# A change to a kernel

A Trainium2 kernel in raw Bass. Each change is traced through the code before it is run; then its result is given, and at the end why.

## The inputs

From the reference program:

~~~python
D_MODEL = 1024
BATCH = 1
SEQ = 1024
DEPTH = 1
CHUNK = 64
HEAD_DIM = 64
RWKV_HEADS = 8
D_RWKV = RWKV_HEADS * HEAD_DIM
SB_HEADS = 8
D_SB = SB_HEADS * HEAD_DIM
DECAY_LORA = 64
AAA_LORA = 64
GATE_LORA = 128
D_FF = 4 * D_MODEL
Q_BLOCK = 128
DEEPNORM_ALPHA = (2.0 * DEPTH) ** 0.25
DEEPNORM_BETA = (8.0 * DEPTH) ** -0.25
LN_EPS = 1e-5
ADALN_EPS = 1e-6
GN_EPS = 64e-5
RW_SIZES = (D_RWKV, D_RWKV, D_RWKV, DECAY_LORA, AAA_LORA, GATE_LORA)
REST_SIZES = (D_SB, D_SB, D_SB, D_MODEL, D_MODEL)
D_SHIFT = sum(RW_SIZES)
D_IN = D_SHIFT + sum(REST_SIZES)
kernel_name = 'rwkv7_stickbreaking_hybrid_deepnorm_adaln'
_drawn_inputs = setup_inputs
def setup_inputs(seed: int = 0) -> dict:
    key = jax.random.key(seed)
    ks = jax.random.split(key, 28)
    nrm = lambda i, shape, s: jax.random.normal(ks[i], shape, jnp.float32) * s
    L = DEPTH
    beta = DEEPNORM_BETA
    col_scale = jnp.concatenate([
        jnp.ones((2 * D_RWKV,), jnp.float32), jnp.full((D_RWKV,), beta, jnp.float32),
        jnp.ones((DECAY_LORA + AAA_LORA + GATE_LORA + 2 * D_SB,), jnp.float32),
        jnp.full((D_SB,), beta, jnp.float32), jnp.ones((2 * D_MODEL,), jnp.float32)])
    return {
        'x': nrm(0, (BATCH, SEQ, D_MODEL), 1.0),
        'c': nrm(1, (BATCH, D_MODEL), 1.0),
        'w_ada': nrm(2, (L, D_MODEL, 6 * D_MODEL), D_MODEL ** -0.5),
        'b_ada': nrm(3, (L, 6 * D_MODEL), 0.02),
        'w_in': nrm(4, (L, D_MODEL, D_IN), D_MODEL ** -0.5) * col_scale,
        'mu_shift': jax.random.uniform(ks[5], (L, D_SHIFT), jnp.float32),
        'rw_w0': jax.random.uniform(ks[6], (L, D_RWKV), jnp.float32, -6.0, 1.0),
        'rw_w2': nrm(7, (L, DECAY_LORA, D_RWKV), 0.1 * DECAY_LORA ** -0.5),
        'rw_a0': nrm(8, (L, D_RWKV), 0.5),
        'rw_a2': nrm(9, (L, AAA_LORA, D_RWKV), 0.5 * AAA_LORA ** -0.5),
        'rw_g2': nrm(10, (L, GATE_LORA, D_RWKV), GATE_LORA ** -0.5),
        'rw_kk': 0.85 + nrm(11, (L, D_RWKV), 0.05),
        'rw_ka': 1.0 + nrm(12, (L, D_RWKV), 0.05),
        'rw_rk': nrm(13, (L, RWKV_HEADS, HEAD_DIM), 0.1),
        'rw_gn_g': 1.0 + nrm(14, (L, D_RWKV), 0.05),
        'rw_gn_b': nrm(15, (L, D_RWKV), 0.02),
        'w_branch_a': nrm(16, (L, D_RWKV, D_MODEL), beta * D_RWKV ** -0.5),
        'w_branch_b': nrm(17, (L, D_SB, D_MODEL), beta * D_SB ** -0.5),
        'w_out': nrm(18, (L, D_MODEL, D_MODEL), beta * D_MODEL ** -0.5),
        'ln1_g': 1.0 + nrm(19, (L, D_MODEL), 0.05),
        'ln1_b': nrm(20, (L, D_MODEL), 0.02),
        'w_ff1': nrm(21, (L, D_MODEL, D_FF), beta * D_MODEL ** -0.5),
        'b_ff1': nrm(22, (L, D_FF), 0.02),
        'w_ff2': nrm(23, (L, D_FF, D_MODEL), beta * D_FF ** -0.5),
        'b_ff2': nrm(24, (L, D_MODEL), 0.02),
        'ln2_g': 1.0 + nrm(25, (L, D_MODEL), 0.05),
        'ln2_b': nrm(26, (L, D_MODEL), 0.02),
    }
def setup_inputs(seed=0):
    import zlib
    import numpy as np
    out = dict(_drawn_inputs(seed))
    spreads = {}
    factors = {'b_ada': 5.811,
     'rw_w2': 8.0,
     'rw_a0': 5.136,
     'rw_a2': 4.366,
     'rw_kk': 5.751,
     'rw_ka': 5.86,
     'rw_rk': 2.719,
     'rw_gn_g': 22.148,
     'rw_gn_b': 61.392,
     'ln1_b': 2.959,
     'b_ff1': 8.0,
     'b_ff2': 5.849,
     'ln2_b': 2.806}
    for name, (base, spread) in spreads.items():
        noise = np.random.default_rng([zlib.crc32(name.encode()), seed]).standard_normal(out[name].shape)
        drawn = base * np.exp(spread * noise) if base else spread * noise
        out[name] = __import__('jax').numpy.asarray(drawn.astype(out[name].dtype))
    for name, factor in factors.items():
        out[name] = (out[name] * factor).astype(out[name].dtype)
    return out
~~~

## The kernel

This version passes the check below. Parts that the changes do not touch are left out, as marked.

~~~python
from contextlib import ExitStack
import numpy as np
import concourse.bass as bass
from concourse import mybir
F32 = mybir.dt.float32
BF16 = mybir.dt.bfloat16
ALU = mybir.AluOpType
ACT = mybir.ActivationFunctionType
ds = bass.ds
P = 128
SEQ = 1024
D = 1024
KT = D // P
TT = SEQ // P
HALF = 512
DR = 512
PAIRS = DR // P
# ... lines 18 to 39 left out
for _name, _n in (("mu", NSH), ("w0", 8 * PAIRS), ("bff1", DFF // P), ("bada", 6 * KT)):
# ... lines 41 to 68 left out
def credit(eng, sems):
    for s in sems:
        eng.sem_inc(s, 1)
# ... lines 72 to 84 left out
def turns(eng, n, prologue, turn, epilogue):
# ... lines 86 to 88 left out
    with eng.Fori(1, n - 1) as p:
# ... lines 90 to 96 left out
def weight_buffers(es, nc, tag, units):
    return [[es.enter_context(nc.sbuf_tensor(f"{tag}_{n}{u}", [P, KT, P], d)) for u in range(units)]
            for n, d in (("stage", F32), ("whi", BF16), ("wlo", BF16))]
def first_weights(nc, tag, buffers, source):
    stage, hi, lo = buffers
    s_in, s_hi, s_lo = ([nc.alloc_semaphore(f"{tag}_first_{n}{u}") for u in range(len(stage))] for n in ("in", "hi", "lo"))
    def load(sp):
        for u in range(len(stage)):
            for dst, src in source(u, 0):
                sp.dma_start(stage[u][:, dst, :], src).then_inc(s_in[u], 16)
    def split_hi(act, u):
        act.wait_ge(s_in[u], 16 * len(source(u, 0)))
        act.activation(hi[u][:], stage[u][:], ACT.Copy).then_inc(s_hi[u], 1)
    def cut_lo(eng, u):
        eng.wait_ge(s_hi[u], 1)
        eng.tensor_tensor(lo[u][:], stage[u][:], hi[u][:], ALU.subtract).then_inc(s_lo[u], 1)
    def ready(pe, u):
        pe.wait_ge(s_lo[u], 1)
    return load, split_hi, cut_lo, ready
def split_stream(es, nc, tag, count, units, source, w_used, buffers=None, done=None):
    stage, hi, lo = buffers or weight_buffers(es, nc, tag, units)
# ... lines 118 to 122 left out
    def load_step(sp, i):
        col = i * P if isinstance(i, int) else sp.snap(i * P)
        for u in range(units):
            for w in {0: (0,), 1: range(1, units)}.get(u, ()):
                sp.wait_ge(lo_ready[w], i + 1)
            parts = source(u, col)
            for dst, src in parts:
                sp.dma_start(stage[u][:, dst, :], src).then_inc(loaded[u], 16)
    def load(sp):
        with sp.Fori(done, count) as i:
            load_step(sp, i)
    st = Net()
    def split_hi(act, i, u):
        act.wait_ge(loaded[u], (i + (1 - done)) * (16 * len(source(u, 0))))
        act.wait_ge(w_used[u], i + 1)
        act.activation(hi[u][:], stage[u][:], ACT.Copy).then_inc(hi_ready[u], 1)
    def cut_lo(pool, i, u):
        pool.wait_ge(hi_ready[u], i + (1 - done))
        pool.tensor_tensor(lo[u][:], stage[u][:], hi[u][:], ALU.subtract).then_inc(lo_ready[u], 1)
    def split_lo(pool, first=True):
        if first:
            credit(pool, st.free)
        with pool.Fori(0, count) as i:
            for u in range(units):
                cut_lo(pool, i, u)
    st.stage, st.hi, st.lo, st.loaded, st.hi_ready, st.lo_ready = stage, hi, lo, loaded, hi_ready, lo_ready
    st.load_step, st.free = load_step, lo_ready * (1 + done)
    st.load, st.split_hi, st.split_lo, st.cut_lo = load, split_hi, split_lo, cut_lo
# ... lines 151 to 153 left out
    for x, (kt, slot) in enumerate(zip(kts, slots)):
# ... lines 155 to 164 left out
def phase_start(nc, g, a):
    with ExitStack() as es:
        sb = lambda n, s, d=F32: es.enter_context(nc.sbuf_tensor(n, s, d))
        psum = lambda n, w=HALF: es.enter_context(nc.psum_tensor(n, [P, w], F32))
        sem = lambda n: nc.alloc_semaphore(n)
        rows, crows = sb("rows", [P, P]), sb("crows", [KT, P])
        s_in, s_tr, s_zero, s_one, s_cols, s_tab = (sem(f"par_{n}") for n in "in tr zero one cols tab".split())
# ... lines 172 to 176 left out
        s_const, s_c = sem("par_const"), sem("par_c")
# ... lines 178 to 187 left out
        ada_ps = [psum(f"ada_ps{u}") for u in range(2)]
        HK = KT // 2
        s_wada = [[sem(f"ada_in{n}_{half}") for half in range(2)] for n in range(BY_PE)]
        s_rows, s_copy, s_reset = (sem(f"ada_{n}") for n in "rows copy reset".split())
        s_sum, s_wlate = ([sem(f"ada_{n}{u}") for u in range(2)] for n in "sum wlate".split())
        s_sig, s_sil, s_ada, s_late, s_lstep, s_lsum, s_lada = (sem(f"ada_{n}") for n in "sig sil ada late lstep lsum lada".split())
        s_din = [sem(f"dense_in{d}") for d in range(2)]
        s_dhi, s_dlo, s_th = (sem(f"dense_{n}") for n in "hi lo th".split())
        s_low, s_lhalf, s_lraw, s_lshift = (sem(f"last_{n}") for n in "low half raw shift".split())
# ... lines 197 to 205 left out
        s_x = [sem(f"h_x{t}") for t in range(TT)]
        s_st, s_mv, s_sd, s_rs, s_xn, s_turn, s_hf, s_hi, s_lo0, s_lo1 = (
            sem(f"h_{n}") for n in "st mv sd rs xn turn hf hi lo0 lo1".split())
        pieces = [(kt, h) for kt in range(KT) for h in range(2)]
        NH = len(pieces)
        w_used, s_raw, s_shift = ([sem(f"zs_{n}{u}") for u in range(2)] for n in "used raw shift".split())
        s_pad, s_diff = sem("zs_pad"), sem("zs_diff")
        raw = [sb(f"zs_rawt{u}", [P, SEQ + 1]) for u in range(2)]
        diff = sb("zs_dift", [P, SEQ])
        ps = [psum(f"zs_ps{u}", SEQ) for u in range(2)]
        h_ps = [psum(f"h_ps{u}")[:] for u in range(2)]
# ... lines 217 to 219 left out
        ws = split_stream(
            es, nc, "zs", steps, 2, lambda u, i: [(slice(0, KT), w[:, :, START_TILES[i // P][u] * P:START_TILES[i // P][u] * P + P])], w_used)
        block = es.enter_context(nc.Block())
        @block.sync
        def _(sp):
# ... lines 225 to 239 left out
            for y, name in enumerate(PAIR_ROWS):
                sp.dma_start(rows[at8 + y:at8 + 8 * PAIRS:8, :], pair_vecs[name].rearrange("(t p) -> t p", p=P)).then_inc(s_in, 16)
            ws.load_step(sp, 0)
# ... lines 243 to 254 left out
            ws.load_step(sp, 1)
# ... lines 256 to 261 left out
            ws.load_step(sp, 2)
            late(2)
            ws.load_step(sp, 3)
# ... lines 265 to 269 left out
        def _(pe):
# ... lines 271 to 302 left out
            def first_kt(u, kt):
                pe.wait_ge(s_lo0, kt + 1)
                pe.wait_ge(s_lo1, kt + 1)
                for y, (w_, h_) in enumerate(((ws.hi[u], g.a_hi), (ws.hi[u], g.a_lo), (ws.lo[u], g.a_hi))):
# ... lines 307 to 311 left out
            credit(pe, w_used)
# ... lines 313 to 347 left out
            last.then_inc(w_used[0], 1)
# ... lines 349 to 351 left out
            last.then_inc(w_used[1], 1)
# ... lines 353 to 360 left out
            for i in range(1, steps):
                for u in range(2):
                    pe.wait_ge(ws.lo_ready[u], i + 2)
                    pe.wait_ge(s_raw[u], i + 1)
                    if (i, u) == (steps - 1, 1):
                        for h in range(2):
                            for n in range(3 * KT):
                                w_, h_ = ((ws.hi[u], g.a_hi), (ws.hi[u], g.a_lo), (ws.lo[u], g.a_hi))[n % 3]
# ... lines 369 to 371 left out
                    else:
                        gemm_rows(pe, ps[u], ws.hi[u], ws.lo[u], g.a_hi, g.a_lo, range(KT), range(KT)).then_inc(w_used[u], 1)
# ... lines 374 to 379 left out
        def _(act):
            act.wait_ge(s_tr, 1)
            act.activation(csig[:], ps[0][:, P:P + KT], ACT.Sigmoid).then_inc(s_sig, 1)
# ... lines 383 to 392 left out
            credit(act, s_raw)
# ... lines 394 to 414 left out
            for i in range(steps):
                for u in range(2):
# ... lines 417 to 422 left out
                    act.wait_ge(w_used[u], i + 2)
                    act.wait_ge(s_shift[u], i + 1)
                    act.activation(raw[u][:, 1:SEQ + 1], ps[u][:], ACT.Copy).then_inc(s_raw[u], 1)
# ... lines 426 to 434 left out
                if i == 1:
                    act.activation(g.z[0:LORA_W, NSH - 2, :], g.z[0:LORA_W, NSH - 2, :], ACT.Tanh).then_inc(s_th, 1)
                    act.activation(g.z[:, NSH - 1, :], g.z[:, NSH - 1, :], ACT.Sigmoid).then_inc(s_th, 1)
        @block.vector
        def _(dve):
            dve.memset(rows[:], 0.0).then_inc(s_zero, 1)
            dve.memset(g.ones[:], 1.0).then_inc(s_one, 1)
            credit(dve, s_shift)
# ... lines 443 to 473 left out
            for t in range(TT):
                if t == 1:
                    dve.wait_ge(s_sig, 1)
# ... lines 477 to 490 left out
            dve.tensor_scalar(g.cols[:, at8 + 7:at8 + 8 * PAIRS:8], g.cols[:, ka:at8 + 8 * PAIRS:8], -1.0, 1.0, ALU.mult, ALU.add).then_inc(s_tab, 1)
            def low(n):
# ... lines 493 to 495 left out
                dve.tensor_tensor(g.a_lo[:, kt, at], hf[n % NB][:], g.a_hi[:, kt, at], ALU.subtract).then_inc(s_lo1, 1)
            for n in range(NH):
# ... lines 498 to 502 left out
                dve.tensor_copy(g.a_hi[:, kt, h * HALF:(h + 1) * HALF], hf[n % NB][:]).then_inc(s_hi, 1)
# ... lines 504 to 506 left out
            def shift(i, u):
# ... lines 508 to 510 left out
                dve.tensor_tensor(diff[:], raw[u][:, 0:SEQ], raw[u][:, 1:SEQ + 1], ALU.subtract).then_inc(s_diff, 1)
                dve.wait_ge(s_diff, 2 * i + u + 1)
                dve.scalar_tensor_tensor(g.z[:, tile, :], diff[:], g.cols[:, mu + tile:mu + tile + 1], raw[u][:, 1:SEQ + 1],
# ... lines 514 to 544 left out
        def _(pool):
            credit(pool, ws.lo_ready)
            ws.cut_lo(pool, 0, 0)
            for n in range(0, NH, 2):
# ... lines 549 to 551 left out
                pool.tensor_tensor(g.a_lo[:, kt, at], hf[n % NB][:], g.a_hi[:, kt, at], ALU.subtract).then_inc(s_lo0, 1)
# ... lines 553 to 573 left out
def value_weights(g):
    stage = [g.z[:, at, :].rearrange("p (k n) -> p k n", n=DR) for at in V_STAGE]
    hi, lo = (g.z[:, at:at + 2, :].rearrange("p a n -> p (a n)").bitcast(BF16).rearrange("p (k n) -> p k n", n=DR) for at in (4, 8))
    return stage, hi, lo
# ... lines 578 to 585 left out
def merge_source(a):
    w, wa, wb = (t[0].rearrange("(k p) n -> p k n", p=P) for t in (a["w_in"], a["w_branch_a"], a["w_branch_b"]))
    def source(u, i):
        if u < 2:
            return [(slice(0, KT), w[:, :, ds(i + (COL_GA, COL_GB)[u], P)])]
        return [(slice(0, PAIRS), wa[:, :, ds(i, P)]), (slice(PAIRS, KT), wb[:, :, ds(i, P)])]
    return source
def values(g):
    return [c[:, PAIRS:KT, :].rearrange("p a n -> p (a n)").bitcast(F32).rearrange("p (a n) -> p a n", a=PAIRS)
            for c in (g.c_hi, g.c_lo)]
def phase_stick(nc, g, a):
    with ExitStack() as es:
        sem = lambda n: nc.alloc_semaphore(n)
        flat = lambda t: t.rearrange("p a n -> p (a n)")
        v = values(g)
        vd = [flat(g.z[:, 10 + 2 * h:12 + 2 * h, :]).rearrange("p (a n) -> p a n", a=PAIRS) for h in range(2)]
        spare = [flat(t[:]).bitcast(F32).rearrange("p (a n) -> p a n", n=SEQ) for t in (g.b_hi, g.b_lo)]
        second = es.enter_context(nc.sbuf_tensor("sb_qk", [P, 2, SEQ], F32))
        o32, ahead = (es.enter_context(nc.sbuf_tensor(f"sb_{n}", [P, SEQ], F32)) for n in ("o32", "ahead"))
        qk = [[g.z[:, at, :] for at in FIRST_PAIR], [second[:, u, :] for u in range(2)]]
        rest = [g.z[:, at, :] for at in (4, 5, 8, 9)]
        attT = [[spare[par][:, e, :].rearrange("p (a n) -> p a n", n=P) for e in range(2)] for par in range(2)]
        prod = [spare[b // 2][:, 2 + b % 2, :] for b in range(4)]
        psum = lambda n, w: es.enter_context(nc.psum_tensor(n, [P, w], F32))
        zps = [psum(f"z_ps{e}", SEQ) for e in range(2)]
        trps = [psum(f"tr_ps{b}", HALF) for b in range(2)]
        ops, gps = psum("o_ps", HALF), psum("g_ps", HALF)
        w_used = [sem(f"sb_used{u}") for u in range(2)]
        s_zero, s_vs, s_dv, s_vd, s_half, s_qk, s_z, s_sig, s_scan, s_tr, s_pv, s_o, s_ohi, s_olo = (
            sem(f"sb_{n}") for n in "zero vs dv vd half qk z sig scan tr pv o ohi olo".split())
        s_tre = [sem(f"sb_tre{b}") for b in range(2)]
        LAST = TT - 1
        NS = PAIRS * TT
        s_late = sem("sb_late")
        ENDS = ({LAST: ((0, SEQ),)}, {LAST: ((0, HALF),)})
        EVEN = P - 16
        halves = [(1, 0), (0, 0), (1, 1), (0, 1)]
        groups = [(i, e, k0, min(k0 + 4, i + 1)) for i in range(TT) for e in range(2) for k0 in range(0, i + 1, 4)]
        NG = len(groups)
        assert NG % 2 == 0
# ... lines 626 to 632 stand in the diff
            sp.dma_start(vd[1][1:EVEN + 1], v[1][0:EVEN]).then_inc(s_vs, 16)
            sp.dma_start(vd[1][EVEN + 1:P], v[1][EVEN:P - 1]).then_inc(s_vs, 16)
            sp.dma_start(vd[1][0:1, :, P:HALF], v[1][P - 1:P, :, 0:HALF - P]).then_inc(s_vs, 16)
            sp.dma_start(vd[1][0:1, :, 0:P], g.reset[0:1, :].rearrange("p (a n) -> p a n", n=P)).then_inc(s_vs, 16)
            ws.load(sp)
            load_next(sp)
        @block.gpsimd
        def _(pool):
            credit(pool, ws.free)
            def output(p, t1=SEQ):
                pool.wait_ge(s_ohi, p + 1)
                pool.tensor_tensor(g.c_lo[:, p + PAIRS, 0:t1], o32[:, 0:t1], g.c_hi[:, p + PAIRS, 0:t1], ALU.subtract).then_inc(s_olo, 1)
            for p in range(PAIRS):
                if p:
                    output(p - 1)
                if p + 2 < PAIRS:
                    for u in (1, 0):
                        ws.cut_lo(pool, p + 2, u)
            for u in range(3):
                cut_next(pool, u)
            output(PAIRS - 1, HALF)
        @block.vector
        def _(dve):
            dve.memset(ahead[:, 0:SEQ - P], 0.0).then_inc(s_zero, 1)
            dve.tensor_copy(ahead[:, SEQ - P:SEQ], g.tile("ahead")).then_inc(s_zero, 1)
            dve.wait_ge(s_zero, 2)
            for n in range(NS):
                nk = (n % TT + 1) * P
                for e in range(2):
                    b = 2 * (n % 2) + e
                    dve.wait_ge(s_sig, 2 * n + e + 1)
# ... lines 664 to 666 left out
                    masked = ahead[:, SEQ - nk:SEQ][:, ::-1]
# ... lines 668 to 673 left out
            at = slice(HALF, SEQ)
            dve.wait_ge(s_o, NS)
# ... lines 676 to 679 left out
        def _(pe):
            credit(pe, w_used * 2 + [s_half] * 2)
            def project(p, x, c0, c1, out):
                u, h = halves[x]
                if c0 == 0:
                    if h == 0:
                        pe.wait_ge(ws.lo_ready[u], p + 2)
                    if p:
                        pe.wait_ge(s_qk, p * 4 + x)
                for kt in range(c0, c1):
                    for y, (w_part, a_part) in enumerate(((ws.hi[u], g.a_hi), (ws.hi[u], g.a_lo), (ws.lo[u], g.a_hi))):
                        mm = pe.matmul(out, w_part[:, kt, :], a_part[:, kt, h * HALF:(h + 1) * HALF], start=(kt == 0 and y == 0),
                                       stop=(kt == KT - 1 and y == 2))
                if c1 == KT:
                    mm.then_inc(s_half if h == 0 else w_used[u], 1)
            def scores(n):
# ... lines 696 to 698 left out
                if n:
                    pe.wait_ge(s_sig, 2 * n)
                if i == 0:
                    pe.wait_ge(s_qk, p * 4 + 2)
                if i == HALF // P:
                    pe.wait_ge(s_qk, p * 4 + 4)
                for b in range(0, nk, HALF):
                    b1 = min(nk, b + HALF)
                    for e in range(2):
                        rows = slice(HD * e, HD * e + HD)
                        last = pe.matmul(zps[e][:, b:b1], q[rows, i * P:(i + 1) * P], k[rows, b:b1], start=True, stop=True)
                        if b1 == nk:
                            last.then_inc(s_z, 1)
            def turn(n, e):
                p, i = n // TT, n % TT
                pe.wait_ge(s_scan, 2 * n + e + 1)
                for x in of_unit[i, e]:
                    _, _, k0, k1 = groups[x]
# ... lines 717 to 722 left out
            def outputs(n, part):
                p, i = n // TT, n % TT
                mid = (i + 2) // 2
                if part == 0:
# ... lines 727 to 732 left out
                        pe.wait_ge(s_o, n)
                for kt in (range(0, mid), range(mid, i + 1))[part]:
                    of = vd if kt == i else v
                    for e in range(2):
                        at = kt % 4 * P + HD * e
                        last = pe.matmul(ops[HD * e:HD * e + HD, n % 4 * P:(n % 4 + 1) * P], of[kt // 4][:, p, at:at + HD],
# ... lines 739 to 749 stand in the diff
                    turn(n, e)
                    if n:
# ... lines 752 to 757 stand in the diff
                nk = (n % TT + 1) * P
                for e in range(2):
                    act.wait_ge(s_z, 2 * n + e + 1)
                    if n >= 2:
                        act.wait_ge(s_scan, 2 * (n - 2) + e + 1)
                    act.activation(rest[2 * (n % 2) + e][:, 0:nk], zps[e][:, 0:nk], ACT.Sigmoid, scale=-HD ** -0.5).then_inc(s_sig, 1)
            def projected(p, x, src):
                u, h = halves[x]
                if h == 0:
                    act.wait_ge(s_half, p * 2 + x + 1)
                else:
                    act.wait_ge(w_used[u], p + 2)
                act.activation(qk[p % 2][u][:, h * HALF:(h + 1) * HALF], src, ACT.Copy).then_inc(s_qk, 1)
            def evacuated(n):
                p, i = n // TT, n % TT
                for e in range(2):
                    for x in of_unit[i, e]:
                        _, _, k0, k1 = groups[x]
# ... lines 776 to 780 left out
            def output(n):
# ... lines 782 to 785 left out
                act.activation(o32[:, i * P:(i + 1) * P], ops[:, n % 4 * P:(n % 4 + 1) * P], ACT.Copy).then_inc(s_o, 1)
                for t0, t1 in ENDS[p + 1 == PAIRS].get(i, ()):
                    act.wait_ge(s_o, n + 1)
                    act.activation(g.c_hi[:, p + PAIRS, t0:t1], o32[:, t0:t1], ACT.Copy).then_inc(s_ohi, 1)
            credit(act, [s_qk] * 4)
            breaks(0)
            for n in range(NS):
                p, i = n // TT, n % TT
                if n + 1 < NS:
                    breaks(n + 1)
                if p + 1 < PAIRS and i % 2:
                    projected(p + 1, i // 2, gps[:])
                evacuated(n)
                if n:
                    output(n - 1)
                if p + 2 < PAIRS and i >= 6:
                    ws.split_hi(act, p + 2, (1, 0)[i - 6])
                if p + 1 == PAIRS and i < 3:
                    split_next(act, i)
            output(NS - 1)
def phase_recurrence(nc, g, a):
    with ExitStack() as es:
        sb = lambda n, s=(P, HALF): es.enter_context(nc.sbuf_tensor(f"rec_{n}", list(s), F32))
        bank = lambda n: es.enter_context(nc.psum_tensor(f"rw_{n}", [P, HALF], F32))
        NB, NT, NC, B = 8, 4, 8, 32
        TURNS = 2 * PAIRS
# ... lines 812 to 821 left out
        W, mk = ([c[:, at:at + 2, :].rearrange("p a n -> p (a n)").bitcast(F32).rearrange("p (b x n) -> p b x n", x=2, n=CH)
                  for at in (PAIRS, PAIRS + 2)] for c in (g.c_hi, g.c_lo))
# ... lines 824 to 846 left out
        v = values(g)
        load_next, split_next, cut_next, _ = first_weights(nc, "sb", qk_buffers(g), lambda u, i: qk_source(a)(u, P))
        vd, EVEN = g.z[:, 10:12, :].rearrange("p a n -> p (a n)").rearrange("p (a n) -> p a n", a=PAIRS), P - 16
        block = es.enter_context(nc.Block())
# ... lines 851 to 870 left out
        def _(sp):
# ... lines 872 to 898 left out
            load_next(sp)
# ... lines 900 to 908 left out
        def _(pool):
# ... lines 910 to 925 left out
                pool.tensor_tensor(kt_[:], k2[:], eN[:], ALU.mult).then_inc(s["KT"], 1)
# ... lines 927 to 934 left out
            for t in range(TURNS):
# ... lines 936 to 940 left out
                if t >= TURNS - 2:
                    for kt in range((t - TURNS + 2) * PAIRS, (t - TURNS + 3) * PAIRS):
# ... lines 943 to 948 left out
            for u in range(2):
                cut_next(pool, u)
        @block.scalar
        def _(act):
# ... lines 953 to 988 left out
            def decay_rate(n):
# ... lines 990 to 993 left out
                act.activation(sg[:], TL[:], ACT.Sigmoid, bias=col(n, W0)).then_inc(s["sg"], 1)
            def learning_rate(n):
# ... lines 996 to 1000 left out
                act.activation(av[:], BC[:], ACT.Sigmoid, bias=col(n, A0)).then_inc(s["a"], 1)
# ... lines 1002 to 1053 left out
            def value_weight(kt):
# ... lines 1055 to 1057 left out
                if kt == PAIRS:
                    act.wait_ge(s["du"], UNITS)
                act.activation(v_hi[:, kt, :], v_stage[kt // 2][:, kt % 2, :], ACT.Copy).then_inc(s["vhi"], 1)
            def turn(t):
# ... lines 1062 to 1076 left out
                if t == TURNS - 1:
                    value_weight(PAIRS)
# ... lines 1079 to 1082 left out
                if t == TURNS - 1:
                    value_weight(PAIRS + 1)
                correction(t, 3)
                if t == TURNS - 1:
                    value_weight(PAIRS + 2)
                natural(t, "bn", W[f][:, :, 1, :].rearrange("p (e j) n -> p j e n", e=2), q4(BA).rearrange("p j (e n) -> p j e n", e=2))
                natural(t, "an", rhs[:, :, 0:HD].rearrange("p (e j) n -> p j e n", e=2), q4(BB).rearrange("p j (e n) -> p j e n", e=2))
                if t == TURNS - 1:
                    value_weight(PAIRS + 3)
# ... lines 1092 to 1145 left out
            split_next(act, 0)
            value(6)
            split_next(act, 1)
            value(7)
        @block.vector
        def _(dve):
# ... lines 1152 to 1400 left out
        def _(pe):
# ... lines 1402 to 1406 left out
            def dense(u, first, end):
# ... lines 1408 to 1410 left out
                if first == 0:
# ... lines 1412 to 1417 left out
                _, hi, lo = dense_w[d]
                for x in range(first, end):
                    kt, (w_part, a_part) = x // 3, ((hi, g.a_hi), (hi, g.a_lo), (lo, g.a_hi))[x % 3]
# ... lines 1421 to 1442 left out
            def spread(dst, small, done):
                for j in range(NT):
                    for e in range(2):
                        last = pe.matmul(dst[heads[e], j * P:(j + 1) * P], small[:, 2 * j + e:2 * j + e + 1].to_broadcast([P, HD]), ident,
                                         start=True, stop=True)
                last.then_inc(s[done], 1)
# ... lines 1449 to 1486 left out
            def deviations(ll):
# ... lines 1488 to 1492 left out
                spread(TL, ri, "rb")
            def gate(ll):
# ... lines 1495 to 1571 left out
            def turn(t):
# ... lines 1573 to 1630 left out
                gate(lll)
# ... lines 1632 to 1692 left out
            steps[1] += [lambda: gate(end - 2)]
# ... lines 1694 to 1697 left out
            steps[9] = [lambda: outputs(end), lambda: gate(end - 1)]
# ... lines 1699 to 1702 left out
            steps[17] = [lambda: gate(end)]
            pe.wait_ge(s["vlo"], KT)
            for tt in range(TT):
# ... lines 1706 to 1710 left out
                for third in range(3):
                    for step in steps.get(3 * tt + third, ()):
                        step()
                    for n in range(KT * third, KT * third + KT):
                        kt, (act_part, w_part) = n // 3, ((g.a_hi, v_hi), (g.a_hi, v_lo), (g.a_lo, v_hi))[n % 3]
# ... lines 1716 to 1718 left out
def gate_rows(es, nc, g, ps):
    diag = [es.enter_context(nc.sbuf_tensor(f"gr_diag{u}", [P, CPH, P], F32)) for u in range(2)]
    s_diag, s_mm, s_row = (nc.alloc_semaphore(f"gr_{n}") for n in "diag mm row".split())
    jobs = [(g.g1, "g1", 0), (g.g1, "g1", 1), (g.g2, "g2", 0), (g.g2, "g2", 1)]
    def diagonals(dve):
        for x, (_, name, h) in enumerate(jobs):
# ... lines 1725 to 1729 left out
    def spread(pe, part):
        for x in part:
            pe.wait_ge(s_diag, x + 1)
            if x >= 2:
                pe.wait_ge(s_row, x - 1)
            pe.matmul(ps[:, x % 2 * HALF:(x % 2 + 1) * HALF], g.ones[:], diag[x % 2][:].rearrange("p a n -> p (a n)"), start=True, stop=True).then_inc(s_mm, 1)
    def store(act, part):
        for x in part:
            dst, _, h = jobs[x]
            act.wait_ge(s_mm, x + 1)
            act.activation(dst[:, h * HALF:(h + 1) * HALF], ps[:, x % 2 * HALF:(x % 2 + 1) * HALF], ACT.Copy).then_inc(s_row, 1)
    return diagonals, spread, store, (s_row, len(jobs))
def phase_merge(nc, g, a):
    with ExitStack() as es:
        sb = lambda n, s, d=F32: es.enter_context(nc.sbuf_tensor(f"mg_{n}", s, d))
        sem = lambda n: nc.alloc_semaphore(f"mgs_{n}")
        w_used = [sem(f"used{u}") for u in range(3)]
# ... lines 1747 to 1753 stand in the diff
        diagonals, spread, store, (s_row, rows) = gate_rows(es, nc, g, ps[3])
        ws = split_stream(es, nc, "mg", KT, 3, merge_source(a), w_used, g.merge_buffers)
# ... lines 1756 to 1763 stand in the diff
            def finish(i):
                pool.wait_ge(s_hi, i + 1)
                pool.tensor_tensor(g.b_lo[:, ds(i, 1), :].rearrange("p a n -> p (a n)"), m[:],
                                   g.b_hi[:, ds(i, 1), :].rearrange("p a n -> p (a n)"), ALU.subtract).then_inc(s_lo, 1)
            def turn(i):
                for u in range(3):
                    ws.cut_lo(pool, i + 1, u)
                finish(i)
            with pool.Fori(0, MID) as i:
                turn(i)
            for kt in range(EARLY_OUT, KT):
                pool.wait_ge(s_ohi, kt - EARLY_OUT + 1)
                pool.tensor_tensor(g.wo[1][:, kt - EARLY_OUT, :], g.x1[:, kt, :], g.wo[0][:, kt - EARLY_OUT, :], ALU.subtract).then_inc(s_olo, 1)
            with pool.Fori(MID, KT - 1) as i:
                turn(i)
            for kt in range(EARLY_OUT):
                pool.wait_ge(s_ohi, KT - EARLY_OUT + kt + 1)
# ... lines 1781 to 1798 stand in the diff
            step(0, True)
            with pe.Fori(1, KT - 1) as i:
                step(i, False)
            i = KT - 1
            pe.wait_ge(ws.lo_ready[0], i + 2)
            pe.wait_ge(s_sa, i + 1)
            gemm_rows(pe, ps[0], ws.hi[0], ws.lo[0], g.a_hi, g.a_lo, range(KT), range(KT)).then_inc(w_used[0], 1)
            pe.wait_ge(ws.lo_ready[2], i + 2)
            pe.wait_ge(s_pa, i + 1)
            gemm_rows(pe, ps[2], ws.hi[2], ws.lo[2], g.c_hi, g.c_lo, range(PAIRS), range(PAIRS)).then_inc(s_ya, 1)
            pe.wait_ge(ws.lo_ready[1], i + 2)
            pe.wait_ge(s_sb, i + 1)
            gemm_rows(pe, ps[1], ws.hi[1], ws.lo[1], g.a_hi, g.a_lo, range(KT), range(KT)).then_inc(w_used[1], 1)
            pe.wait_ge(s_pb, i + 1)
            for at in token_half:
                for kt in range(PAIRS, KT):
                    for y, (w, c) in enumerate(((ws.hi[2], g.c_hi), (ws.hi[2], g.c_lo), (ws.lo[2], g.c_hi))):
                        mm = pe.matmul(ps[3][:, at], w[:, kt, :], c[:, kt, at], start=(kt == PAIRS and y == 0), stop=(kt == KT - 1 and y == 2))
                mm.then_inc(s_ybh, 1)
        @block.scalar
        def _(act):
# ... lines 1820 to 1830 stand in the diff
                        act.wait_ge(s_ya, KT)
                        for kt in range(EARLY_OUT):
                            act.activation(g.c_hi[:, kt, :], g.x1[:, kt, :], ACT.Copy).then_inc(s_ohi, 1)
                if last:
                    for h in range(2):
# ... lines 1836 to 1841 stand in the diff
            step(0, False, True)
            with act.Fori(1, MID) as i:
                step(i, False)
            for kt in range(EARLY_OUT, KT):
                act.wait_ge(s_scaled, KT)
                act.activation(g.wo[0][:, kt - EARLY_OUT, :], g.x1[:, kt, :], ACT.Copy).then_inc(s_ohi, 1)
            with act.Fori(MID, KT - 1) as i:
                step(i, False)
            step(KT - 1, True)
        @block.vector
# ... lines 1852 to 1857 stand in the diff
                dve.tensor_tensor(ga[:], ga[:], ps[2][:], ALU.mult).then_inc(s_pa, 1)
                dve.wait_ge(s_sb, i + 2)
                dve.wait_ge(w_used[2], i + 2)
                dve.tensor_tensor(gb[:], gb[:], ps[3][:], ALU.mult).then_inc(s_pb, 1)
                dve.wait_ge(s_pb, i + 2)
                dve.wait_ge(s_pa, i + 2)
                dve.wait_ge(s_lo, i + 1)
                dve.tensor_tensor(m[:], ga[:], gb[:], ALU.add).then_inc(s_m, 1)
            with dve.Fori(0, MID) as i:
# ... lines 1867 to 1869 left out
            for kt in range(KT):
                dve.tensor_tensor(g.x1[:, kt, :], g.x1[:, kt, :], g.g1, ALU.mult).then_inc(s_scaled, 1)
            with dve.Fori(MID, KT - 1) as i:
                turn(i)
            i = KT - 1
            dve.wait_ge(s_sa, i + 2)
            dve.wait_ge(s_ya, i + 1)
            dve.tensor_tensor(ga[:], ga[:], ps[2][:], ALU.mult).then_inc(s_pa, 1)
# ... lines 1878 to 1880 left out
            for h, at in enumerate(token_half):
# ... lines 1882 to 1884 left out
                dve.tensor_tensor(m[:, at], ga[:, at], gb[:, at], ALU.add).then_inc(s_mh, 1)
                dve.wait_ge(s_hih, h + 1)
                dve.tensor_tensor(g.b_lo[:, i, at], m[:, at], g.b_hi[:, i, at], ALU.subtract).then_inc(s_lo, 1)
def ff_part(pe, out, hi, lo, g, t0, t1):
    for kt in range(KT):
        for y, (w, act) in enumerate(((hi, g.a_hi), (hi, g.a_lo), (lo, g.a_hi))):
            last = pe.matmul(out[:, t0:t1], w[:, kt, :], act[:, kt, t0:t1], start=(kt == 0 and y == 0), stop=(kt == KT - 1 and y == 2))
    return last
def phase_out(nc, g, a):
    with ExitStack() as es:
        sb = lambda n, s=(P, D), d=F32: es.enter_context(nc.sbuf_tensor(f"ou_{n}", list(s), d))
        names = "vec brow mm y s1 v1 sd1 r1 n1 gain bias keep s2 v2 sd2 r2 n2 turn hf hi lo tail_hf tail_hi".split()
# ... lines 1897 to 1905 left out
        ps = g.ps
        turned = [es.enter_context(nc.psum_tensor(f"ou_turned{u}", [P, D], F32)) for u in range(2)]
        block = es.enter_context(nc.Block())
# ... lines 1909 to 1912 left out
        early = [[staged[:, u] for u in range(2)]] + [[parts[:, x, u] for u in range(2)] for x in range(2)]
        load_early, split_early, cut_early, early_ready = first_weights(nc, "ff0", early, lambda u, i: [(slice(0, KT), w1[:, :, u * P:(u + 1) * P])])
        load_next, split_next, cut_next, _ = first_weights(nc, "ff1", ff_buffers(g), lambda u, i: [(slice(0, KT), w1[:, :, (2 + u) * P:(3 + u) * P])])
# ... lines 1916 to 1923 left out
        def low(eng, t):
            if inside(t):
                wait(eng, t, "hi")
                eng.tensor_tensor(g.a_lo[:, :, tok(t)], hf[:], g.a_hi[:, :, tok(t)], ALU.subtract).then_inc(s["lo"], 1)
        @block.sync
        def _(sp):
# ... lines 1930 to 1937 left out
            load_next(sp)
        @block.scalar
        def _(act):
            def piece(t):
# ... lines 1942 to 1944 left out
                wait(act, t - 1, "lo")
# ... lines 1946 to 1951 left out
                act.activation(g.a_hi[:, 0:mine, tok(t)], hf[:, 0:mine, :], ACT.Copy).then_inc(s["hi"], 1)
# ... lines 1953 to 1973 left out
            for u in range(2):
                split_next(act, u)
            piece(LAST)
        @block.gpsimd
        def _(pool):
# ... lines 1979 to 1983 left out
            for u in range(2):
                cut_next(pool, u)
        @block.vector
        def _(dve):
# ... lines 1988 to 2031 left out
            wait(dve, LAST - 1, "lo")
# ... lines 2033 to 2037 left out
            dve.tensor_copy(g.a_hi[:, half:KT, tok(LAST)], hf[:, half:KT, :]).then_inc(s["tail_hi"], 1)
# ... lines 2039 to 2041 left out
        def _(pe):
# ... lines 2043 to 2062 left out
            wait(pe, TT // 2 - 1, "lo")
            for u in range(2):
                early_ready(pe, u)
                wait(pe, LAST - 1 + u, "y")
                ff_part(pe, ps[u], early[1][u], early[2][u], g, 0, HALF)
            def middle(u, x, w, act):
                for kt in range(KT):
                    pe.matmul(ps[u][:, HALF:SEQ - P], w[:, kt, :], act[:, kt, HALF:SEQ - P], start=(x == 0 and kt == 0), stop=(x == 2 and kt == KT - 1))
            wait(pe, LAST - 1, "hi")
            middle(0, 0, early[1][0], g.a_hi)
            middle(0, 1, early[2][0], g.a_hi)
            wait(pe, LAST - 1, "lo")
            middle(0, 2, early[1][0], g.a_lo)
            turned_tile(LAST)
            ff_part(pe, ps[1], early[1][1], early[2][1], g, HALF, SEQ - P)
            wait(pe, LAST, "lo")
            for u in range(2):
                ff_part(pe, ps[u], early[1][u], early[2][u], g, SEQ - P, SEQ)
def ff_buffers(g):
    tile = lambda at: g.z[:, at, :].rearrange("p (k n) -> p k n", n=P)
    part = lambda at, x: g.z[:, at, x * HALF:(x + 1) * HALF].bitcast(BF16).rearrange("p (k n) -> p k n", n=P)
    return [tile(10 + u) for u in range(2)], [part(12 + u, 0) for u in range(2)], [part(12 + u, 1) for u in range(2)]
def ff_weights(nc, g, a):
    ff = Net()
    w1 = a["w_ff1"][0].rearrange("(k p) n -> p k n", p=P)
    stage, ff.hi, ff.lo = ff_buffers(g)
    loaded, hi_ready, ff.lo_ready, ff.used = ([nc.alloc_semaphore(f"ff1_{n}{u}") for u in range(2)] for n in "in hi lo used".split())
    def load(sp, m, u, col):
        sp.wait_ge(ff.lo_ready[u], m + 1)
        sp.dma_start(stage[u], w1[:, :, ds(col, P)]).then_inc(loaded[u], 16)
    def split_hi(act, m, u):
        act.wait_ge(loaded[u], (m - 1) * 16)
        act.wait_ge(ff.used[u], m + 1)
        act.activation(ff.hi[u], stage[u], ACT.Copy).then_inc(hi_ready[u], 1)
    def split_lo(pool, m, u):
        pool.wait_ge(hi_ready[u], m - 1)
        pool.tensor_tensor(ff.lo[u], stage[u], ff.hi[u], ALU.subtract).then_inc(ff.lo_ready[u], 1)
    ff.load, ff.split_hi, ff.split_lo = load, split_hi, split_lo
    return ff
def phase_mlp(nc, g, a, out):
    with ExitStack() as es:
        sb = lambda n, s, d=F32: es.enter_context(nc.sbuf_tensor(f"ff_{n}", s, d))
        sem = lambda n: nc.alloc_semaphore(f"ffs_{n}")
# ... lines 2106 to 2110 left out
        r = [sb(f"r{u}", [P, SEQ]) for u in range(2)]
        ps1 = g.ps
        wide = [es.enter_context(nc.psum_tensor(f"ff_ps2_{u}", [P, D], F32)) for u in range(2)]
# ... lines 2114 to 2116 left out
        s_relu, s_sq, s_uhi, s_ulo = ([sem(f"{n}{u}") for u in range(2)] for n in "relu sq uhi ulo".split())
        s_l2, s_m2, s_h2, s_o2, s_mm2, s_acc = (sem(n) for n in "l2 m2 h2 o2 mm2 acc".split())
# ... lines 2119 to 2121 left out
        s_vec, s_st, s_mv, s_sd, s_rs, s_gain, s_bias, s_last, s_out = (
            sem(n) for n in "vec st mv sd rs gain bias last out".split())
        block = es.enter_context(nc.Block())
        def steps(eng, first, step):
            first()
            with eng.Fori(0, (NGR - 2) // 2) as r_:
# ... lines 2128 to 2132 left out
        def _(sp):
            def group(gr, first):
                for t in range(first, GT):
                    ff.load(sp, gr * 2 + t // 2, t % 2, gr * (GT * P) + t * P)
# ... lines 2137 to 2139 left out
            with sp.Fori(1, NGR) as gr:
# ... lines 2141 to 2152 left out
        def _(act):
# ... lines 2154 to 2168 left out
            def first():
# ... lines 2170 to 2176 left out
            credit(act, s_relu)
            steps(act, first, step)
# ... lines 2179 to 2182 left out
        def _(pool):
            credit(pool, ff.lo_ready * 3 + s_ulo + [s_o2])
# ... lines 2185 to 2195 left out
            def first():
# ... lines 2197 to 2202 left out
            steps(pool, first, step)
        @block.vector
        def _(dve):
            credit(dve, [s_acc])
# ... lines 2207 to 2236 left out
            def first():
# ... lines 2238 to 2251 left out
            steps(dve, first, step)
        @block.tensor
        def _(pe):
            credit(pe, [s_mm2] + s_used1 * 2)
            def group(gr, begun=0):
                for t in range(GT):
# ... lines 2258 to 2263 left out
                    gemm_rows(pe, (wide if begun else ps1)[u], ff.hi[u], ff.lo[u], g.a_hi, g.a_lo, range(KT), range(KT)).then_inc(s_used1[u], 1)
# ... lines 2265 to 2278 left out
def setup(nc, es):
    g = Net()
    sb = lambda n, s, d=F32: es.enter_context(nc.sbuf_tensor(n, s, d))
# ... lines 2282 to 2289 left out
    g.a_hi = sb("a_hi", [P, KT, SEQ], BF16)
    g.a_lo = sb("a_lo", [P, KT, SEQ], BF16)
    g.c_hi = sb("c_hi", [P, KT, SEQ], BF16)
    g.c_lo = sb("c_lo", [P, KT, SEQ], BF16)
    return g
def build(nc, a, out):
    with ExitStack() as es:
        g = setup(nc, es)
        g.z = es.enter_context(nc.sbuf_tensor("z", [P, NSH, SEQ], F32))
        g.x1, g.g1, g.g2 = g.z[:, 0:TT, :], g.z[:, TT, :], g.z[:, TT + 1, :]
        with ExitStack() as lead:
            g.low_rank = lead.enter_context(nc.sbuf_tensor("low_rank", [P, HALF], F32))
            with nc.cleanup_on_exit():
                phase_start(nc, g, a)
            with nc.cleanup_on_exit():
                phase_recurrence(nc, g, a)
        with ExitStack() as both:
            g.b_hi, g.b_lo = (both.enter_context(nc.sbuf_tensor(n, [P, KT, SEQ], BF16)) for n in ("b_hi", "b_lo"))
            g.wo = [g.z[:, at:at + 2, :].rearrange("p a n -> p (a n)").bitcast(BF16).rearrange("p (k n) -> p k n", n=D) for at in (10, 12)]
            with ExitStack() as merge:
                g.merge_buffers = weight_buffers(merge, nc, "mg", 3)
                with nc.cleanup_on_exit():
                    phase_stick(nc, g, a)
                with nc.cleanup_on_exit():
                    phase_merge(nc, g, a)
            g.ps = [es.enter_context(nc.psum_tensor(f"tokens_ps{u}", [P, D], F32)) for u in range(2)]
            with nc.cleanup_on_exit():
                phase_out(nc, g, a)
        with nc.cleanup_on_exit():
            phase_mlp(nc, g, a, out[0])
_INS = ["x", "c", "w_ada", "b_ada", "w_in", "mu_shift", "rw_w0", "rw_w2", "rw_a0", "rw_a2", "rw_g2", "rw_kk", "rw_ka", "rw_rk",
        "rw_gn_g", "rw_gn_b", "w_branch_a", "w_branch_b", "w_out", "ln1_g", "ln1_b", "w_ff1", "b_ff1", "w_ff2", "b_ff2",
        "ln2_g", "ln2_b"]
def kernel(**inputs):
# ... lines 2324 to 2329 left out
    out = nc.dram_tensor("out", [1, SEQ, D], F32, kind="ExternalOutput").ap()
# ... lines 2331 to 2333 left out
~~~

## The check

Each version is built for the chip and then run in the instruction-level simulator with its race detector on. The run must end, and the outputs must be finite and agree with the reference within bounds. A version can fail by a data race, a semaphore race, a deadlock, NaN or inf, wrong values, a read of memory that it has not written, or a refusal by the build. The simulator fills memory that was never written with NaN and refuses most reads of bytes that still belong to an earlier tile.

## Change 1, to the kernel above

~~~diff
--- before.py
+++ after.py
@@ -626,7 +626,10 @@
         of_unit = {(i, e): [x for x, gr in enumerate(groups) if gr[:2] == (i, e)] for i in range(TT) for e in range(2)}
         turned = lambda n, e: n // TT * NG + of_unit[n % TT, e][-1] + 1
         ws = split_stream(es, nc, "sb", PAIRS, 2, qk_source(a), w_used, qk_buffers(g), done=2)
-        load_next, split_next, cut_next, _ = first_weights(nc, "mg", g.merge_buffers, merge_source(a))
+        load_next, split_next, cut_next, next_ready = first_weights(nc, "mg", g.merge_buffers, merge_source(a))
+        PARTS = 3 * KT
+        AHEAD = {i: range(4 * (i - 1), 4 * i) for i in range(1, TT - 1)}
+        assert sum(map(len, AHEAD.values())) == PARTS
         block = es.enter_context(nc.Block())
         @block.sync
         def _(sp):
@@ -739,11 +742,21 @@
                                          attT[n % 2][e][:, kt, :], start=(kt == 0), stop=(kt == i))
                 if part == (i > 0):
                     last.then_inc(s_pv, 1)
+            def first_gate(out, part, h):
+                hi, lo = g.merge_buffers[1][0], g.merge_buffers[2][0]
+                for x in part:
+                    kt, (w, act) = x // 3, ((hi, g.a_hi), (hi, g.a_lo), (lo, g.a_hi))[x % 3]
+                    pe.matmul(out, w[:, kt, :], act[:, kt, h * HALF:(h + 1) * HALF], start=(x == 0), stop=(x == PARTS - 1))
             scores(0)
             for n in range(NS):
                 p, i = n // TT, n % TT
                 if n + 1 < NS:
                     scores(n + 1)
+                if p + 1 == PAIRS and i in AHEAD:
+                    if AHEAD[i].start == 0:
+                        next_ready(pe, 0)
+                        pe.wait_ge(s_qk, PAIRS * 4)
+                    first_gate(gps[:], AHEAD[i], 1)
                 if p + 1 < PAIRS:
                     project(p + 1, i // 2, i % 2 * (KT // 2), (i % 2 + 1) * (KT // 2), gps[:])
                 for e in range(2):
@@ -752,6 +765,8 @@
                         outputs(n - 1, e)
             for part in range(2):
                 outputs(NS - 1, part)
+            pe.wait_ge(s_sig, 2 * NS)
+            first_gate(zps[0][:, 0:HALF], range(PARTS), 0)
         @block.scalar
         def _(act):
             def breaks(n):
@@ -1747,7 +1762,7 @@
         s_ya, s_sa, s_sb, s_pa, s_pb, s_m, s_hi, s_lo, s_wout, s_ohi, s_olo = (sem(n) for n in "ya sa sb pa pb m hi lo wout ohi olo".split())
         ga, gb, m = sb("ga", [P, SEQ]), sb("gb", [P, SEQ]), sb("m", [P, SEQ])
         ps = [es.enter_context(nc.psum_tensor(f"mg_ps{u}", [P, SEQ], F32)) for u in range(4)]
-        s_scaled = sem("scaled")
+        s_scaled, s_early = sem("scaled"), sem("early")
         s_ybh, s_gh, s_mh, s_hih = (sem(f"last_{n}") for n in "yb g m hi".split())
         token_half = [slice(h * HALF, (h + 1) * HALF) for h in range(2)]
         MID = 3
@@ -1756,8 +1771,10 @@
         block = es.enter_context(nc.Block())
         @block.sync
         def _(sp):
+            ws.load_step(sp, 1)
             sp.dma_start(g.x1[:], a["w_out"][0].rearrange("(k p) n -> p k n", p=P)).then_inc(s_wout, 16)
-            ws.load(sp)
+            with sp.Fori(2, KT) as i:
+                ws.load_step(sp, i)
         @block.gpsimd
         def _(pool):
             credit(pool, ws.free + [s_lo])
@@ -1781,18 +1798,21 @@
                 pool.tensor_tensor(g.c_lo[:, kt, :], g.x1[:, kt, :], g.c_hi[:, kt, :], ALU.subtract).then_inc(s_olo, 1)
         @block.tensor
         def _(pe):
-            credit(pe, w_used)
+            credit(pe, w_used + w_used[0:1])
             def step(i, first):
-                for u in range(2):
+                for u in range(first, 2):
                     pe.wait_ge(ws.lo_ready[u], i + 2)
                     pe.wait_ge((s_sa, s_sb)[u], i + 1)
                     gemm_rows(pe, ps[u], ws.hi[u], ws.lo[u], g.a_hi, g.a_lo, range(KT), range(KT)).then_inc(w_used[u], 1)
-                    if first:
-                        spread(pe, range(2 * u, 2 * u + 2))
+                if first:
+                    pe.wait_ge(s_early, 1)
+                    pe.wait_ge(s_sa, i + 2)
+                    spread(pe, range(2))
                 pe.wait_ge(ws.lo_ready[2], i + 2)
                 pe.wait_ge(s_pa, i + 1)
                 gemm_rows(pe, ps[2], ws.hi[2], ws.lo[2], g.c_hi, g.c_lo, range(PAIRS), range(PAIRS)).then_inc(s_ya, 1)
                 if first:
+                    spread(pe, range(2, 4))
                     pe.wait_ge(s_row, rows)
                 pe.wait_ge(s_pb, i + 1)
                 gemm_rows(pe, ps[3], ws.hi[2], ws.lo[2], g.c_hi, g.c_lo, range(PAIRS, KT), range(PAIRS, KT)).then_inc(w_used[2], 1)
@@ -1820,11 +1840,15 @@
             credit(act, [s_sa, s_sb])
             def step(i, last, first=False):
                 for u, (gate, ready, free) in enumerate(((ga, s_sa, s_pa), (gb, s_sb, s_pb))):
-                    act.wait_ge(w_used[u], i + 2)
-                    act.wait_ge(free, i + 1)
-                    act.activation(gate[:], ps[u][:], ACT.Sigmoid).then_inc(ready, 1)
-                    if first:
-                        store(act, range(2 * u, 2 * u + 2))
+                    if first and u == 0:
+                        act.activation(ga[:, token_half[0]], ps[0][:, token_half[0]], ACT.Sigmoid).then_inc(s_early, 1)
+                        act.activation(ga[:, token_half[1]], ps[3][:, token_half[1]], ACT.Sigmoid).then_inc(s_sa, 1)
+                    else:
+                        act.wait_ge(w_used[u], i + 2)
+                        act.wait_ge(free, i + 1)
+                        act.activation(gate[:], ps[u][:], ACT.Sigmoid).then_inc(ready, 1)
+                    if first and u:
+                        store(act, range(2))
                     if not last:
                         ws.split_hi(act, i + 1, u)
                     elif u == 0:
@@ -1836,6 +1860,8 @@
                         act.wait_ge(s_mh, h + 1)
                         act.activation(g.b_hi[:, i, token_half[h]], m[:, token_half[h]], ACT.Copy).then_inc(s_hih, 1)
                     return
+                if first:
+                    store(act, range(2, 4))
                 act.wait_ge(s_m, i + 1)
                 act.activation(g.b_hi[:, ds(i, 1), :].rearrange("p a n -> p (a n)"), m[:], ACT.Copy).then_inc(s_hi, 1)
                 ws.split_hi(act, i + 1, 2)
@@ -1852,6 +1878,7 @@
         def _(dve):
             credit(dve, [s_pa, s_pb])
             diagonals(dve)
+            dve.wait_ge(s_early, 1)
             def turn(i):
                 dve.wait_ge(s_sa, i + 2)
                 dve.wait_ge(s_ya, i + 1)
~~~

### Trace

1. Hunks in order.
 - Stick setup: `next_ready` gets a name; `PARTS = 3 * KT` and `AHEAD` (keys 1..6, four indices each) are new.
 - Stick PE: `first_gate` multiplies merge weight buffer 0 by `g.a_hi`/`g.a_lo`. Token half 1 goes into `gps` during the last pair, and half 0 into `zps[0][:, 0:HALF]` after the last `outputs`.
 - Merge setup: semaphore `s_early`.
 - Merge SP: `load_step(sp, 1)` moves ahead of the `w_out` load; the loop becomes `Fori(2, KT)`.
 - Merge PE: a second credit on `w_used[0]`; `step(0)` skips the u=0 product; `spread` is split around the `ps[2]` product.
 - Merge ACT: the first `ga` comes from `ps[0]` half 0 and `ps[3]` half 1; `store` calls move.
 - Merge DVE: a wait on `s_early`.

2. `AHEAD` count. i=1 gives 0..3, i=3 gives 8..11, i=6 gives 20..23. The total is 24 = 3*8, so the assert holds. `start` falls only at x=0 and `stop` only at x=23. For x=4: kt=1, pair (hi, a_lo). Every kt receives its three products.

3. Is `gps` free at n=25? The projections of pairs 1, 2 and 3 each add 4 to `s_qk`, on top of a credit of 4. The last `projected(3, 3, gps[:])` runs at n=23 and brings `s_qk` to 16. The new `pe.wait_ge(s_qk, PAIRS * 4)` is 16, so the last evacuation has finished. In pair 3 no `project` runs, since `p + 1 < PAIRS` is false. The group stays open across turns, but `gps` fills one 2 KiB bank alone, and the Trainium skill's PSUM page says `first_mm` clears bits only in the bank it writes, so starts in `zps`, `trps` or `ops` leave it intact.

4. Could `next_ready(pe, 0)` deadlock at n=25? It needs Pool's `cut_next(pool, 0)`, which needs ACT's `split_next(act, 0)` at the end of n=24 and Pool past `output(2)`. `output(2)` needs `s_ohi` 3, produced in ACT's `output(23)` at n=24. That requires PE's `outputs(23, ...)`, issued in PE iteration 24. ACT's `breaks(25)` needs `scores(25)`, also issued in PE iteration 24; `evacuated(24)` needs `turn(24)`, again iteration 24. SP's `load_next` follows a stream of earlier pairs. All the producers precede the wait, so there is no cycle. `s_lo[0]` at 1 also implies that hi was written and that the load of all KT slices (`slice(0, KT)` for u<2) is in.

5. Is `zps[0]` free at the tail? `s_sig` has no credit and gains 2 per unit, so 2*NS = 64 is the finish of the last sigmoid. PE waits for exactly 64 before overwriting bank 0. ACT's remaining `output(31)` reads `ops`, another bank. Operands are BF16 weights [P, 128] by BF16 activations [P, 512] into 512 fp32, one bank, which is legal.

6. Do the results survive under new names? Stick allocates `zps0` (2 banks), `zps1` (2), `tr_ps0`, `tr_ps1`, `o_ps`, `g_ps`: banks 0-1, 2-3, 4, 5, 6, 7 in order. Merge allocates four of two banks: `ps[0]` is 0-1, `ps[3]` is 6-7. So `ps[0]` half 0 is bank 0 and `ps[3]` half 1 is bank 7, the banks written. Both sets fill all eight banks from the same starting state; ascending placement is inferred from order, and the allocator is not printed. The bytes were really written, so no NaN fill is met. These are raw PSUM tensors, not pool tiles with slots, and no printed line makes allocation touch bytes.

7. Are the last matmuls, which carry no increment, ordered before ACT's unwaited reads? They lie in different `cleanup_on_exit` scopes. `phase_out` ends with `ff_part(pe, ps[u], ..., SEQ - P, SEQ)`, also without an increment, for a consumer in the next scope. The scope exit has to finish PE before clearing semaphores; its body is not printed, but this dependence is the same as that existing one.

8. Merge counters for u=0. PE credits `w_used[0]` to 2. ACT `split_hi(1, 0)` wants 2: met, and the readers of hi[0] ended in the previous phase. `loaded[0]` is wanted at 16 with done=1, consistent with the old `Fori(done, count)` replaced by 1 then 2..7; `free` gives `lo_ready` 2, so `load_step(1)` passes. PE step 1 wants `lo_ready[0]` 3 (after `cut_lo(1, 0)`) and `s_sa` 2, then raises `w_used[0]` to 3, which ACT step 1 wants. At i=7, PE's `s_sa` wait is 8 and ACT wants `w_used[0]` 9: 2 credits plus seven products is 9.

9. First merge step order. ACT reads banks 0 and 7 while PE fills `ps[1]`, banks 2-3: no collision. PE waits `s_early` 1 and `s_sa` 2 (credit plus the second sigmoid) before `spread(range(2))` writes banks 6 and 7. ACT then waits `w_used[1]` 2, makes `gb`, and `store(range(2))` waits `s_mm` 1 and 2. PE's x=2 waits `s_row` 1, x=3 waits `s_row` 2. ACT's `store(range(2, 4))` precedes its `s_m` wait, and PE's `s_row` wait of 4 precedes the `ps[3]` product. DVE's `s_m` depends on that product, so ACT is not waiting for itself. In between, `split_hi(1, 1)` needs only the loaded stage and `w_used[1]` 2.

10. Does DVE block PE? `diagonals` reuses two buffers; its waits are left out, but x=0 and x=1 spread without DVE's later work, and x=2 needs `s_row` 1 from ACT, which needs no DVE turn. After it DVE waits `s_early`, so both halves of `ga` are ordered before the multiply (`s_early` and `s_sa`). `ps[2]` product and `s_ya` keep their waits.

11. SP reorder: `load_step(1)` writes merge stages whose readers, ACT's `split_next` and Pool's `cut_next`, finished in the prior phase. The `w_out` load into `g.x1` keeps `s_wout`.

12. Weighing: counters, groups and bank handovers agree on every trip traced. The riskiest new access is ACT's unwaited read of `ps[0]` and `ps[3]` across the scope boundary; it is closed by the matching bank order of the two allocation lists and by the phase exit that `phase_out` already relies on. The residual doubt is how the unseen allocator and simulator treat a renamed bank. The forecast is a pass.

Verdict before the run: it passes the check (chance of passing: 81 in 100).

### Result

The version read memory that it had not written, or went out of bounds.

~~~text
RuntimeError: Attempt to read data for psum tensor mg_ps0 (id: 21) accessed memory that's potentially conflicting with
  - z_ps0 (line 609, 
~~~

## Trying a fix

The refused read is of `mg_ps0` (id 21), the merge phase's `ps[0]`; it conflicts with `z_ps0`, made through the lambda at line 609. The message is cut there. `first_gate(zps[0][:, 0:HALF], range(PARTS), 0)` writes the bank as `z_ps0`. That tensor ends with `phase_stick`, and merge allocates `mg_ps0` there. ACT's first Sigmoid reads `ps[0]` before any write through the new tensor, so its bytes still belong to `z_ps0`. The added Sigmoid over `ps[0]` set this off. The Sigmoid over `ps[3]` half 1 makes the same slip: its product was written as `g_ps`. Both results need tensors that outlive the stick phase. Allocating two beside `g.merge_buffers` supplies them, as `g.ps` does for `phase_out` and `phase_mlp`, and keeps both early products.

~~~diff
--- before.py
+++ after.py
@@ -608,7 +608,7 @@
         prod = [spare[b // 2][:, 2 + b % 2, :] for b in range(4)]
         psum = lambda n, w: es.enter_context(nc.psum_tensor(n, [P, w], F32))
-        zps = [psum(f"z_ps{e}", SEQ) for e in range(2)]
+        zps = [g.gate_ps[0], psum("z_ps1", SEQ)]
         trps = [psum(f"tr_ps{b}", HALF) for b in range(2)]
-        ops, gps = psum("o_ps", HALF), psum("g_ps", HALF)
+        ops, gps = (g.gate_ps[1][:, h * HALF:(h + 1) * HALF] for h in range(2))
         w_used = [sem(f"sb_used{u}") for u in range(2)]
         s_zero, s_vs, s_dv, s_vd, s_half, s_qk, s_z, s_sig, s_scan, s_tr, s_pv, s_o, s_ohi, s_olo = (
@@ -1762,5 +1762,5 @@
         s_ya, s_sa, s_sb, s_pa, s_pb, s_m, s_hi, s_lo, s_wout, s_ohi, s_olo = (sem(n) for n in "ya sa sb pa pb m hi lo wout ohi olo".split())
         ga, gb, m = sb("ga", [P, SEQ]), sb("gb", [P, SEQ]), sb("m", [P, SEQ])
-        ps = [es.enter_context(nc.psum_tensor(f"mg_ps{u}", [P, SEQ], F32)) for u in range(4)]
+        ps = [g.gate_ps[0], *(es.enter_context(nc.psum_tensor(f"mg_ps{u}", [P, SEQ], F32)) for u in (1, 2)), g.gate_ps[1]]
         s_scaled, s_early = sem("scaled"), sem("early")
         s_ybh, s_gh, s_mh, s_hih = (sem(f"last_{n}") for n in "yb g m hi".split())
@@ -2336,4 +2336,5 @@
             with ExitStack() as merge:
                 g.merge_buffers = weight_buffers(merge, nc, "mg", 3)
+                g.gate_ps = [merge.enter_context(nc.psum_tensor(f"gate_ps{u}", [P, SEQ], F32)) for u in range(2)]
                 with nc.cleanup_on_exit():
                     phase_stick(nc, g, a)
~~~

Each early product is now written and read through one live tensor, so neither read meets an earlier owner. PSUM stays at eight banks: four shared plus `z_ps1` and two `tr_ps` in stick, four shared plus `mg_ps1` and `mg_ps2` in merge. `ops` and `gps` become halves of one tensor but keep separate banks, so their groups stay apart. The remaining risk is the unincremented matmuls before ACT's reads across the scope exit, which `phase_out` also relies on. A pass is likely. Chance of passing: 88 in 100.

The patched version passed the check.

The pass confirms that handing both halves over in `g.gate_ps` ends the refusal, though neither half was tested alone; the patched version was not run on a chip. One tensor now holds each result from its matmul to its Sigmoid, wherever it is placed. If the old allocations shared banks as step 6 inferred, a chip would compute the same values before and after the patch. In that case the patch only quiets the check and takes away the reliance on placement. It adds no wait and gives up no part of the change, and the printed code shows no other place to mend.

## Why change 1 failed

The deciding rule is the check's: most reads of bytes that still belong to an earlier tile are refused, whatever values they hold, and this Sigmoid's read is one of them. Before the change, every merge read of `ps[0]` or `ps[3]` followed a merge matmul into the same tensor: the `u = 0` product came before the first Sigmoid, so nothing in PSUM crossed the phase boundary.

On a chip (not run) only the checker would likely object. The Trainium skill's PSUM page says that data persists even across executes, and the message shows the overlap for half 0. For half 1, `g_ps` under `mg_ps3` rests on an allocator that is not printed.

The trace in hindsight. Step 6 went wrong. It asked whether results survive under new names, then closed with "The bytes were really written, so no NaN fill is met" and "These are raw PSUM tensors, not pool tiles with slots". It assumed that ownership applies only to pool tiles and that matching banks suffice. The check as printed also refuses most reads of bytes that "still belong to an earlier tile", and the step itself listed the stick and merge tensors as separate allocations on the same banks.

Step 7 cites `phase_out` as precedent. That supports the ordering at scope exit, but not the renaming: `g.ps` is allocated once in `build`, and `phase_out` and `phase_mlp` both take it from there (`ps = g.ps`, `ps1 = g.ps`). `g.merge_buffers` is shared in the same way. Those lines would have shown that a surviving result needs a tensor outliving both phases, which is what the patched version gives it.

Step 12 repeats the error by calling the access closed by "the matching bank order". The counters of steps 2, 3 and 8 recount correctly.

To carry over. When a change leaves a result in PSUM for a later phase to read, check that both phases use one tensor allocated outside them. Under this checker, a fresh allocation at the same address does not inherit the written bytes.
